# A change to a kernel

A Trainium2 kernel in Tile for eight cores. Each change is traced through the code before it is run; then its result is given, and at the end why.

## The inputs

From the reference program:

~~~python
D_MODEL = 1024
BATCH = 1
SEQ = 256
DEPTH = 2
N_A_LAYERS = DEPTH // 2
N_B_LAYERS = DEPTH - N_A_LAYERS
NORM_EPS = 1e-6
MEM_LEN = 256
MEM_HEADS = 4
MEM_HEAD_DIM = D_MODEL // 8
MEM_WIDTH = MEM_HEADS * MEM_HEAD_DIM
SSD_HEAD_DIM = 64
SSD_INNER = 3 * D_MODEL // 2
SSD_HEADS = SSD_INNER // SSD_HEAD_DIM
SSD_GROUPS = 4
SSD_STATE = 128
CONV_WIDTH = 4
SSD_CHUNK = 128
DT_MIN = 1e-3
DT_MAX = 1e-1
CONV_CH = SSD_INNER + 2 * SSD_GROUPS * SSD_STATE
A_IN_WIDTH = SSD_INNER + CONV_CH + SSD_HEADS + MEM_WIDTH
A_MIX_WIDTH = SSD_INNER + MEM_WIDTH
HEAD_DIM = 64
Q_HEADS = D_MODEL // HEAD_DIM
KV_HEADS = 4
WINDOW = 128
ATTN_BLOCK = 128
ROT_DIM = HEAD_DIM // 4
ROPE_THETA = 500000.0
Q_WIDTH = Q_HEADS * HEAD_DIM
KV_WIDTH = KV_HEADS * HEAD_DIM
B_MIX_WIDTH = Q_WIDTH + MEM_WIDTH
N_EXPERT_GROUPS = 4
EXPERTS_PER_GROUP = 8
N_EXPERTS = N_EXPERT_GROUPS * EXPERTS_PER_GROUP
TOP_K_IN_GROUP = 2
D_EXPERT = D_MODEL // 2
kernel_name = 'yoco_ssd_swa_sink_memory_hmoe'
~~~

The reference program's inputs, by name, type and shape, before any split over the cores:

~~~text
x: bfloat16 [1, 256, 1024]
mem: bfloat16 [1, 256, 1024]
a_norm_w: bfloat16 [1, 1024]
a_in_w: bfloat16 [1, 1024, 4632]
a_conv_w: bfloat16 [1, 4, 2560]
a_conv_b: bfloat16 [1, 2560]
a_dt_bias: bfloat16 [1, 24]
a_a_log: bfloat16 [1, 24]
a_d_skip: bfloat16 [1, 24]
a_gnorm_w: bfloat16 [1, 1536]
a_out_w: bfloat16 [1, 2048, 1024]
kv_norm_w: bfloat16 [1024]
w_kv: bfloat16 [1024, 512]
b_norm_w: bfloat16 [1, 1024]
b_in_w: bfloat16 [1, 1024, 1536]
b_sinks: bfloat16 [1, 16]
b_out_w: bfloat16 [1, 1536, 1024]
mem_norm_w: bfloat16 [2, 1024]
mem_w_kv: bfloat16 [2, 1024, 1024]
ffn_norm_w: bfloat16 [2, 1024]
router_group_w: bfloat16 [2, 1024, 4]
router_group_b: bfloat16 [2, 4]
router_expert_w: bfloat16 [2, 1024, 32]
router_expert_b: bfloat16 [2, 32]
w_gate: bfloat16 [2, 32, 1024, 512]
w_up: bfloat16 [2, 32, 1024, 512]
w_down: bfloat16 [2, 32, 512, 1024]
final_norm_w: bfloat16 [1024]
~~~

## The kernel

This version passes the check below.

~~~python
import math
from contextlib import ExitStack, contextmanager
import ml_dtypes
import numpy as np
import concourse.bass as bass
from concourse import mybir
BF = mybir.dt.bfloat16
F32 = mybir.dt.float32
F16 = mybir.dt.float16
I32 = mybir.dt.int32
ACT = mybir.ActivationFunctionType
ALU = mybir.AluOpType
AX = mybir.AxisListType
GROUPS = [list(range(8))]
EPS = 1e-6
CAP = 64
NEG = -30000.0
P = 128
def input_shard_spec():
    e8 = (None, ("core_a", "core_b", "hbm"), None, None)
    return {"w_gate": e8, "w_up": e8, "w_down": e8}
def _consts16():
    u = np.arange(P)[:, None]
    c = np.arange(P)[None, :]
    key = (u // 64) * 16 + u % 16
    n16, n80 = np.arange(16)[None, :], np.arange(80)[None, :]
    parts = {
        "ident": (u == c),
        "tri": (u <= c),
        "b16": (n16 == u % 16),
        "b80": (n80 == 64 * ((u // 16) % 2) + (u % 16)),
        "iota": np.broadcast_to(np.arange(1, CAP + 1)[None, :], (P, CAP)),
        "bsum": (key == key.T),
        "bsel": (key == np.arange(32)[None, :]),
        "perm": (c % 64 < 16) & (u // 64 == c // 64) & (u % 64 == (c % 64 + 8) % 16),
    }
    off, arrs, n = {}, [], 0
    for k, a in parts.items():
        off[k] = (n, a.shape[1])
        n += a.shape[1]
        arrs.append(a.astype(np.float32))
    return off, np.concatenate(arrs, 1).astype(np.float16)
def _half_consts():
    i = np.arange(8, dtype=np.float64)
    inv = 500000.0 ** (-2.0 * i / 16)
    outs_f, outs_m = [], []
    for half in range(2):
        def tab(base):
            pos = base + np.arange(P)
            ang = inv[:, None] * pos[None, :]
            cs = np.ones((64, P))
            sn = np.zeros((64, P))
            cs[0:8], cs[8:16] = np.cos(ang), np.cos(ang)
            sn[0:8], sn[8:16] = -np.sin(ang), np.sin(ang)
            return np.concatenate([cs, cs]), np.concatenate([sn, sn])
        (c0, s0), (c1, s1), (cq, sq) = tab(0), tab(P), tab(P * half)
        outs_f.append(np.concatenate([c0, c1, cq, s0, s1, sq], 1))
        t = np.arange(P)[:, None]
        s = np.arange(P)[None, :]
        causal = np.where(s <= t, 0.0, 8 * NEG)
        shut = np.full((P, P), 8 * NEG)
        outs_m.append(np.concatenate([np.where(s > t, 0.0, 8 * NEG), causal] if half else [causal, shut], 1))
    return (np.stack(outs_f).astype(np.float16),
            np.stack(outs_m).astype(np.float32).astype(ml_dtypes.bfloat16))
def kernel(tc, ins, outs):
    with ExitStack() as es:
        _body(tc, ins, outs[0], es)
def _body(tc, ins, out, es):
    nc = tc.nc
    pe, ve, ac, gp, sp = nc.tensor, nc.vector, nc.scalar, nc.gpsimd, nc.sync
    es.enter_context(nc.allow_low_precision(reason="half-precision activations"))
    cst = es.enter_context(tc.sbuf_pool(name="cst", bufs=1))
    wt = es.enter_context(tc.sbuf_pool(name="wt", bufs=1))
    ps = es.enter_context(tc.psum_pool(name="ps", bufs=1))
    wk = [None]
    pid_s = sp.partition_id()
    g_s = sp.snap(pid_s // 2)
    h_s = sp.snap(pid_s % 2)
    pid_g = gp.partition_id()
    g_g = gp.snap(pid_g // 2)
    h_g = gp.snap(pid_g % 2)
    uid = [0]
    def sb(shape, dt=F16, pool=None, tag=None, bufs=1):
        uid[0] += 1
        return (pool or wk[0]).tile(shape, dt, name=f"t{uid[0]}", tag=tag or f"t{uid[0]}", bufs=bufs)
    def psm(shape, dt=F32):
        uid[0] += 1
        return ps.tile(shape, dt, name=f"p{uid[0]}", tag="sm", bufs=4)
    def psb(shape, dt=F32):
        uid[0] += 1
        return ps.tile(shape, dt, name=f"p{uid[0]}", tag="hb", bufs=4)
    es.enter_context(tc.manual_schedule())
    phase_n = [0]
    @contextmanager
    def phase():
        phase_n[0] += 1
        with tc.sbuf_pool(name=f"ph{phase_n[0]}", bufs=1, reuse_waits="tile") as p:
            wk[0] = p
            yield
        wk[0] = None
    ph = ExitStack()
    ph.enter_context(phase())
    def next_phase():
        ph.close()
        ph.enter_context(phase())
    rx = {"rv": sb([P, 1024], pool=cst), "XT": sb([P, 8, 2, P], pool=cst), "ye": sb([P, 2, 4, 256], BF, pool=cst),
          "xe": sb([P, 2, 4, 256], pool=cst), "gt": sb([P, 2, 5], F32, pool=cst), "ry": sb([P, 2, 1024], pool=cst)}
    keys = ["rv0", "rv1", "XT", "ye"] + [f"{k}{l}" for k in ("xe", "gt", "ry") for l in range(2)]
    cc = es.enter_context(tc.collective(replica_groups=GROUPS, shared_outs=[t[:] for t in rx.values()], sems=len(keys)))
    rsem = dict(zip(keys, cc.sems))
    for key in keys:
        rx.setdefault(key, rx.get(key[:2]))
    rinc = {}
    def send(key, dst, src, **kw):
        rinc[key] = sum(cc.remote_dma_broadcast_einops(d, s, remote_sem=rsem[key], **kw) for d, s in zip(dst, src))
    def recv(key):
        cc.wait_inc(rsem[key], rinc[key], acquire=[rx[key][:]])
        return rx[key]
    coff, carr = _consts16()
    farr, marr = _half_consts()
    c16_d = nc.inline_tensor(carr, name="c16_tab")
    cf_d = nc.inline_tensor(farr, name="cf_tab")
    cm_d = nc.inline_tensor(marr, name="cm_tab")
    hi_d = nc.inline_tensor(np.array([[0], [1]], np.int32), name="hi_tab")
    hf_d = nc.inline_tensor(np.stack([np.zeros((P, 1)), np.ones((P, 1))]).astype(np.float32), name="hf_tab")
    SYNC = mybir.DependencyInfo(mybir.DependencyClass.Sync, mybir.DependencyReason.DATA)
    stream = []
    hold = [None]
    def ld(dst, src, depth=2):
        d = sp.dma_start(out=dst, in_=src)
        if len(stream) >= depth:
            tc.add_manual_dep(d.ins, stream[-depth].ins.name, SYNC, reason="bounded load queue")
        if hold[0] is not None:
            tc.add_manual_dep(d.ins, hold[0].ins.name, SYNC, reason="exchange goes first")
            hold[0] = None
        stream.append(d)
    def gate(inst):
        hold[0] = inst
    x2d = ins["x"][0]
    a_in = ins["a_in_w"][0]
    xm = sb([P, 1024], BF)
    xp = sb([P, 1024], BF)
    cc16 = sb([P, carr.shape[1]], pool=cst)
    vrA = sb([32, P], BF)
    vrB = sb([48, P], BF)
    cw = ins["a_conv_w"][0]
    cbias = ins["a_conv_b"]
    hit = sb([1, 1], I32, pool=cst)
    gp.dma_start(out=hit[:], in_=hi_d[bass.ds(h_g, 1), :])
    hft = sb([P, 1], F32, pool=cst)
    gp.dma_start(out=hft[:], in_=hf_d[bass.ds(h_g, 1), :, :].rearrange("a p c -> (a p) c"))
    ve.memset(vrA[:], 0.0)
    sp.dma_start(out=xm[:], in_=x2d[bass.ds(h_s * 128, 128), :])
    ac.dma_start(out=vrA[0:8, :], in_=ins["a_norm_w"][0].rearrange("(k p) -> k p", p=P))
    ac.dma_start(out=cc16[:, 0:256], in_=c16_d[:, 0:256])
    ac.dma_start(out=xp[:], in_=x2d[0:128, :])
    ac.dma_start(out=cc16[:, 256:], in_=c16_d[:, 256:])
    cwt = sb([4, 640], BF)
    sp.dma_start(out=cwt[:, 0:384], in_=cw[:, bass.ds(g_s * 384, 384)])
    gp.dma_start(out=cwt[:, 384:512], in_=cw[:, bass.ds(g_g * 128 + 1536, 128)])
    gp.dma_start(out=cwt[:, 512:640], in_=cw[:, bass.ds(g_g * 128 + 2048, 128)])
    gp.dma_start(out=vrA[8:11, :], in_=ins["a_gnorm_w"][0, bass.ds(g_g * 384, 384)].rearrange("(b p) -> b p", p=P))
    def kp(src):
        return src.rearrange("(k p) c -> p k c", p=P)
    def wcol(src, n, width, key):
        t = sb([P, n, width], BF, pool=wt, tag=key)
        ld(t[:], kp(src))
        return t
    w_dt = wcol(a_in[:, bass.ds(g_s * 6 + 4096, 6)], 8, 6, "w_dt")
    w_x = wcol(a_in[:, bass.ds(g_s * 384 + 1536, 384)], 8, 384, "w_x")
    w_bc = sb([P, 8, 256], BF, pool=wt, tag="w_bc")
    ld(w_bc[:, :, 0:128], kp(a_in[:, bass.ds(g_s * 128 + 3072, 128)]))
    ld(w_bc[:, :, 128:256], kp(a_in[:, bass.ds(g_s * 128 + 3584, 128)]))
    def bcast(src_row, n, np_=P):
        t = sb([np_, n], BF, pool=cst)
        gp.dma_start(out=t[:], in_=src_row.partition_broadcast(np_))
        return t
    dtb = bcast(ins["a_dt_bias"][0, bass.ds(g_g * 6, 6)], 6)
    alog = bcast(ins["a_a_log"][0, bass.ds(g_g * 6, 6)], 6)
    cbx = sb([1, 640], BF, pool=cst)
    gp.dma_start(out=cbx[:, 0:384], in_=cbias[:, bass.ds(g_g * 384, 384)])
    gp.dma_start(out=cbx[:, 384:512], in_=cbias[:, bass.ds(g_g * 128 + 1536, 128)])
    gp.dma_start(out=cbx[:, 512:640], in_=cbias[:, bass.ds(g_g * 128 + 2048, 128)])
    nhalf = sb([P, 2], F32, pool=cst)
    gp.memset(nhalf[:], -0.5)
    U = [sb([P, 259]) for _ in range(5)]
    for b in range(4):
        gp.memset(U[b][:, 0:3], 0.0)
    mem_t = [sb([P, 1024], BF, pool=cst) for i in range(2)]
    for i in range(2):
        ld(mem_t[i][:], ins["mem"][0, 128 * i:128 * i + 128, :])
    def memw_load(l):
        t = sb([P, 8, 256], BF, pool=wt, tag="memw")
        src = ins["mem_w_kv"][l]
        ld(t[:, :, 0:128], kp(src[:, bass.ds(g_s * 128, 128)]))
        ld(t[:, :, 128:256], kp(src[:, bass.ds(g_s * 128 + 512, 128)]))
        return t
    memw = [memw_load(0)]
    w_qm = wcol(a_in[:, bass.ds(g_s * 128 + 4120, 128)], 8, 128, "w_qm")
    w_z = wcol(a_in[:, bass.ds(g_s * 384, 384)], 8, 384, "w_z")
    a_out = ins["a_out_w"][0]
    w_oy = sb([P, 3, 1024], BF, pool=wt, tag="w_oy")
    ld(w_oy[:], a_out[bass.ds(g_s * 384, 384), :].rearrange("(b p) c -> p b c", p=P))
    w_om = sb([P, 1024], BF, pool=wt, tag="w_om")
    ld(w_om[:], a_out[bass.ds(g_s * 128 + 1536, 128), :])
    rw, rb = [], []
    def router_load(l):
        t = sb([P, 8, 36], BF, pool=cst)
        sp.dma_start(out=t[:, :, 0:4], in_=kp(ins["router_group_w"][l]))
        sp.dma_start(out=t[:, :, 4:36], in_=kp(ins["router_expert_w"][l]))
        rw.append(t)
    router_load(0)
    NW = 9
    moew = [[{}, {}], [{}, {}]]
    def expert_loads(l):
        for pair in range(2):
            for nm, src in (("g", ins["w_gate"]), ("u", ins["w_up"]), ("d", ins["w_down"])):
                for e in (2 * pair, 2 * pair + 1):
                    shape = [P, 4, 1024] if nm == "d" else [P, 8, 512]
                    late = nm == "d" and pair == 1
                    if late:
                        t = wk[0].tile(shape, BF, name=f"we{l}{nm}{e}", tag=f"we{e}", bufs=1)
                    else:
                        t = wt.tile(shape, BF, name=f"we{l}{nm}{e}", tag="we", bufs=NW)
                    ld(t[:], src[l, e].rearrange("(k p) f -> p k f", p=P))
                    moew[l][pair][nm, e] = t
                    yield
    eq = [expert_loads(0), expert_loads(1)]
    def load_next(l, n):
        for _ in range(n):
            next(eq[l], None)
    load_next(0, 4)
    bw = {}
    def load_b1():
        bw["q"] = wcol(ins["b_in_w"][0][:, bass.ds(g_s * 256, 256)], 8, 256, "w_z")
        bw["x"] = sb([P, 8, 256], BF, pool=wt, tag="w_bc")
        for o, src, n in ((0, ins["b_in_w"][0][:, bass.ds(g_s * 128 + 1024, 128)], 128),
                          (128, ins["w_kv"][:, bass.ds(g_s * 64, 64)], 64), (192, ins["w_kv"][:, bass.ds(g_s * 64 + 256, 64)], 64)):
            ld(bw["x"][:, :, o:o + n], kp(src))
        memw.append(memw_load(1))
    cf = sb([P, 768], pool=cst)
    swm = sb([P, 256], BF, pool=cst)
    flw = sb([P, 256], BF, pool=cst)
    def load_b2():
        ld(cf[:], cf_d[bass.ds(h_s, 1), :, :].rearrange("a p c -> (a p) c"))
        bw["m"] = sb([P, 1024], BF, pool=wt, tag="w_om")
        ld(bw["m"][:], ins["b_out_w"][0][bass.ds(g_s * 128 + 1024, 128), :])
        bw["a"] = sb([P, 2, 1024], BF, pool=wt, tag="w_qm2")
        ld(bw["a"][:], ins["b_out_w"][0][bass.ds(g_s * 256, 256), :].rearrange("(b p) c -> p b c", p=P))
        sp.dma_start(out=swm[:], in_=cm_d[bass.ds(h_s, 1), :, :].rearrange("a p c -> (a p) c"))
        router_load(1)
        for j in range(2):
            for q in range(4):
                sp.dma_start(out=flw[64 * j + 16 * q:64 * j + 16 * q + 16, :],
                             in_=ins["final_norm_w"][256 * q:256 * q + 256].partition_broadcast(16))
    VA = {"an": 0, "gw": 8}
    VB = {"mn": 0, "bn": 16, "kn": 24, "fn": 32}
    def C(name):
        o, n = coff[name]
        return cc16[:, o:o + n]
    ident, tri = C("ident"), cc16[:, coff["tri"][0]:coff["tri"][0] + 128]
    ones = sb([P, P], pool=cst)
    wband = sb([P, 256], pool=cst)
    w2 = sb([P, 256], pool=cst)
    wz = sb([P, 512], pool=cst)
    ve.memset(wz[:], 0.0)
    ve.memset(ones[:], 1.0)
    ones = ones[:]
    def warm(n):
        if n:
            t = psb([P, 512])
            for i in range(n):
                pe.matmul(t[:], wz[:, 0:128], wz[:], start=True, stop=True)
    def rstd_of(ss, n, pool=None):
        np_, w = ss.shape[0], ss.shape[1]
        ms = sb([np_, w], F32)
        ve.tensor_scalar(ms[:], ss, 1.0 / n, EPS, ALU.mult, ALU.add)
        r = sb([np_, w], F32, pool=pool)
        gp.tensor_tensor(r[:], ms[:], nhalf[0:np_, 0:w], op=ALU.pow)
        return r
    def actdummy(func):
        t = sb([1, 2], F32, pool=cst, tag="adum")
        ac.activation(t[:], wz[0:1, 0:2], func)
    warm(11)
    actdummy(ACT.Softplus)
    idb = sb([P, P], BF, pool=cst)
    ve.tensor_copy(idb[:], ident)
    ss2 = sb([P, 2], F32)
    junk = sb([P, 1024], tag="mxs", bufs=1)
    ac.activation(junk[:], xm[:], ACT.Square, accum_out=ss2[:, 1:2])
    vpsA = psm([P, 52], BF)
    pe.transpose(vpsA[:, 0:32], vrA[:], idb[0:32, 0:32])
    for b in range(5):
        pe.transpose(vpsA[:, 32 + 4 * b:36 + 4 * b], cwt[:, 128 * b:128 * b + 128], idb[0:4, 0:4])
    vA = sb([P, 52], F32, pool=cst)
    ve.tensor_copy(vA[:], vpsA[:])
    junk2 = sb([P, 1024], tag="mxs", bufs=1)
    ve.scalar_tensor_tensor(junk2[:], xp[:], 1.0, xp[:], ALU.mult, ALU.mult, accum_out=ss2[:, 0:1])
    stri = sb([P, P], pool=cst)
    neg = sb([P, P], pool=cst)
    slt = sb([P, P], pool=cst)
    bsum = sb([P, 160], F32, pool=cst)
    def derive():
        gp.tensor_copy(wband[:, 128:144], C("b16"))
        gp.tensor_copy(w2[:, 128:208], C("b80"))
        gp.tensor_tensor(slt[:], tri, ident, op=ALU.subtract)
        o = coff["bsum"][0]
        gp.tensor_copy(bsum[:], cc16[:, o:o + 160])
    xT = sb([P, 8, 256])
    r2 = rstd_of(ss2[:], 1024)
    gp.dma_start(out=vrB[0:16, :], in_=ins["mem_norm_w"].rearrange("l (k p) -> (l k) p", p=P))
    gp.dma_start(out=vrB[16:24, :], in_=ins["b_norm_w"][0].rearrange("(k p) -> k p", p=P))
    gp.dma_start(out=vrB[24:32, :], in_=ins["kv_norm_w"].rearrange("(k p) -> k p", p=P))
    gp.dma_start(out=vrB[32:48, :], in_=ins["ffn_norm_w"].rearrange("l (k p) -> (l k) p", p=P))
    gp.tensor_scalar(stri[:], tri, 0.5, None, ALU.is_lt)
    gp.tensor_scalar(neg[:], tri, 0.5, NEG, ALU.is_lt, ALU.mult)
    r_m, r_p = r2[:, 1:2], r2[:, 0:1]
    for hh in range(2):
        for t, src in ((1, xm), (0, xp)):
            tp = psm([P, 4, P], BF)
            for k in range(4):
                kk = hh * 4 + k
                pe.transpose(tp[:, k, :], src[:, 128 * kk:128 * kk + 128], idb[:])
            dst = xT[:, 4 * hh:4 * hh + 4, 128 * t:128 * t + 128]
            if t == 1:
                ve.tensor_tensor(dst, tp[:], vA[:, 4 * hh:4 * hh + 4].unsqueeze(2).to_broadcast([P, 4, P]), op=ALU.mult)
            else:
                for k in range(4):
                    ac.activation(dst[:, k, :], tp[:, k, :], ACT.Copy, scale=vA[:, 4 * hh + k:4 * hh + k + 1])
        warm(1 + hh)
    dgr = sb([P, 2, P])
    ve.tensor_scalar(dgr[:, 0, :], ident, r_p, hft[:], ALU.mult, ALU.mult)
    ve.tensor_scalar(dgr[:, 1, :], ident, r_m, None, ALU.mult)
    diag = sb([P, 5, 4, P])
    def mkdiag(b):
        if b >= 3:
            gp.tensor_tensor(diag[:, b], ident.unsqueeze(1).to_broadcast([P, 4, P]),
                             vA[:, 32 + 4 * b:36 + 4 * b].unsqueeze(2).to_broadcast([P, 4, P]), op=ALU.mult)
            return
        for j in range(4):
            c = 32 + 4 * b + j
            ve.tensor_scalar(diag[:, b, j, :], ident, vA[:, c:c + 1], None, ALU.mult)
    mkdiag(3)
    mkdiag(4)
    dps = psm([P, 2, 6])
    for t in (1, 0):
        for k in range(8):
            pe.matmul(dps[:, t, :], xT[:, k, 128 * t:128 * t + 128], w_dt[:, k, :], start=(k == 0), stop=(k == 7))
    rps = psm([P, 256])
    pe.matmul(rps[:], ones, dgr[:].rearrange("p t c -> p (t c)"), start=True, stop=True)
    rbc = sb([P, 256], F32)
    ac.copy(rbc[:], rps[:])
    dtx = sb([P, 2, 6], F32)
    for t in range(2):
        ve.scalar_tensor_tensor(dtx[:, t, :], dps[:, t, :], r2[:, t:t + 1], dtb[:], ALU.mult, ALU.add)
    dt = sb([P, 2, 6], F32)
    ac.activation(dt[:], dtx[:], ACT.Softplus)
    av = sb([P, 6], F32)
    ac.activation(av[:], alog[:], ACT.Exp)
    mkdiag(0)
    def proj(b):
        if b < 4:
            pp = psm([P, 256])
            for k in range(8):
                lhs = w_x[:, k, 128 * b:128 * b + 128] if b < 3 else w_bc[:, k, 0:128]
                pe.matmul(pp[:], lhs, xT[:, k, :], start=(k == 0), stop=(k == 7))
            ve.tensor_tensor(U[b][:, 3:259], pp[:], rbc[:], op=ALU.mult)
        else:
            pp = psm([P, 131])
            for k in range(8):
                pe.matmul(pp[:], w_bc[:, k, 128:256], xT[:, k, 125:256], start=(k == 0), stop=(k == 7))
            ve.tensor_tensor(U[4][:, 128:259], pp[:], rbc[:, 125:256], op=ALU.mult)
    proj(0)
    adt = sb([P, 2, 6], F32)
    ve.scalar_tensor_tensor(adt[:], dt[:], -1.0, av[:].unsqueeze(1).to_broadcast([P, 2, 6]), ALU.mult, ALU.mult)
    ahi = sb([P, 2, 6])
    ve.tensor_copy(ahi[:], adt[:])
    alo = sb([P, 2, 6])
    ve.tensor_tensor(alo[:], adt[:], ahi[:], op=ALU.subtract)
    mkdiag(1)
    proj(1)
    mkdiag(2)
    proj(2)
    aps = psm([P, 12])
    pe.matmul(aps[:, 0:6], tri, ahi[:, 1, :], start=True, stop=False)
    pe.matmul(aps[:, 0:6], tri, alo[:, 1, :], start=False, stop=True)
    pe.matmul(aps[:, 6:12], stri[:], ahi[:, 0, :], start=True, stop=False)
    pe.matmul(aps[:, 6:12], stri[:], alo[:, 0, :], start=False, stop=True)
    e12 = sb([P, 12], F32)
    ac.activation(e12[:], aps[:], ACT.Exp)
    nac = sb([P, 6], F32)
    ve.tensor_scalar(nac[:], aps[:, 0:6], -1.0, None, ALU.mult)
    sps = [psb([P, 512]) for _ in range(2)]
    for hh in range(2):
        for h3 in range(3):
            h = 3 * hh + h3
            o = sps[hh][:, 128 * h3:128 * h3 + 128]
            pe.matmul(o, ahi[:, 1, h:h + 1].to_broadcast([P, P]), tri, start=True, stop=False)
            pe.matmul(o, alo[:, 1, h:h + 1].to_broadcast([P, P]), tri, start=False, stop=False)
            pe.matmul(o, ident, neg[:], start=False, stop=True)
    E = sb([P, 6, P])
    def expE(h):
        ac.activation(E[:, h, :], sps[h // 3][:, 128 * (h % 3):128 * (h % 3) + 128], ACT.Exp, bias=nac[:, h:h + 1])
    def silu2(dst, src, scale=0.5):
        n = src.shape[-1]
        t = sb([P, n], F32, tag=f"sl{n}", bufs=2)
        ac.activation(t[:], src, ACT.Tanh, scale=scale)
        ve.scalar_tensor_tensor(dst, t[:], 1.0, src, ALU.add, ALU.mult)
    xc = [None, None]
    def xconv(t):
        pp = psm([P, 384])
        for b in range(3):
            o = pp[:, 128 * b:128 * b + 128]
            for j in range(4):
                pe.matmul(o, U[b][:, 128 * t + j:128 * t + j + 128], diag[:, b, j, :], start=(j == 0), stop=False)
            pe.matmul(o, ones[0:1, :], cbx[:, 128 * b:128 * b + 128], start=False, stop=True)
        xx = sb([P, 6, 64])
        silu2(xx[:].rearrange("p h d -> p (h d)"), pp[:])
        xc[t] = xx
    vpsB = psm([P, 48], BF)
    pe.transpose(vpsB[:], vrB[:], idb[0:48, 0:48])
    vB_ = sb([P, 48], F32, pool=cst)
    ve.tensor_copy(vB_[:], vpsB[:])
    def VC(key, i=0, n=8):
        return vB_[:, VB[key] + i:VB[key] + i + n]
    def mem_T(l):
        mT = sb([P, 8, 256], pool=cst, tag="mT")
        for i in range(2):
            for hh in range(2):
                tp = psm([P, 4, P], BF)
                for k in range(4):
                    kk = hh * 4 + k
                    pe.transpose(tp[:, k, :], mem_t[i][:, 128 * kk:128 * kk + 128], idb[:])
                dst = mT[:, 4 * hh:4 * hh + 4, 128 * i:128 * i + 128]
                if hh == 0 or i == 1:
                    ve.tensor_tensor(dst, tp[:], VC("mn", 8 * l + 4 * hh, 4).unsqueeze(2).to_broadcast([P, 4, P]), op=ALU.mult)
                else:
                    for k in range(4):
                        c = VB["mn"] + 8 * l + 4 + k
                        ac.activation(dst[:, k, :], tp[:, k, :], ACT.Copy, scale=vB_[:, c:c + 1])
        return mT
    def mem_kv(l, mT):
        kp_ = psm([P, 256])
        for k in range(8):
            pe.matmul(kp_[:], memw[l][:, k, 0:128], mT[:, k, :], start=(k == 0), stop=(k == 7))
        kT = sb([P, 256], pool=cst)
        ve.tensor_tensor(kT[:], kp_[:], mrbc[:], op=ALU.mult)
        vp = psm([P, 2, P])
        for i in range(2):
            for k in range(8):
                pe.matmul(vp[:, i, :], mT[:, k, 128 * i:128 * i + 128], memw[l][:, k, 128:256], start=(k == 0), stop=(k == 7))
        vm = sb([P, 2, P], pool=cst)
        for i in range(2):
            ac.activation(vm[:, i, :], vp[:, i, :], ACT.Copy, scale=mr[:, i:i + 1])
        return kT, vm
    mss = sb([P, 2], F32)
    for i in range(2):
        jm = sb([P, 1024], tag="mxs", bufs=1)
        ac.activation(jm[:], mem_t[i][:], ACT.Square, accum_out=mss[:, i:i + 1])
    mr = rstd_of(mss[:], 1024, cst)
    dsk = bcast(ins["a_d_skip"][0, bass.ds(g_g * 6, 6)], 6)
    x32 = sb([32, 1024], BF, pool=cst)
    for j in range(2):
        gp.dma_start(out=x32[16 * j:16 * j + 16, :], in_=x2d[bass.ds(pid_g * 16 + 128 * j, 16), :])
    gp.memset(wband[:], 0.0)
    gp.memset(w2[:], 0.0)
    derive()
    proj(3)
    proj(4)
    mT0 = mem_T(0)
    dgm = sb([P, 2, P])
    for i in range(2):
        ve.tensor_scalar(dgm[:, i, :], ident, mr[:, i:i + 1], None, ALU.mult)
    xconv(1)
    mps = psm([P, 256])
    pe.matmul(mps[:], ones, dgm[:].rearrange("p t c -> p (t c)"), start=True, stop=True)
    mrbc = sb([P, 256], F32, pool=cst)
    ac.copy(mrbc[:], mps[:])
    BT = sb([P, 256])
    pp = psm([P, 256])
    for j in range(4):
        pe.matmul(pp[:], diag[:, 3, j, :], U[3][:, j:j + 256], start=(j == 0), stop=False)
    pe.matmul(pp[:], cbx[:, 384:512], ones[0:1, :].unsqueeze(1).to_broadcast([1, 2, P]), start=False, stop=True)
    silu2(BT[:], pp[:])
    dh = sb([P, 6], F32)
    ve.tensor_scalar(dh[:], dsk[:], 0.5, None, ALU.mult)
    CT = sb([P, P])
    pp = psm([P, P])
    for j in range(4):
        pe.matmul(pp[:], diag[:, 4, j, :], U[4][:, 128 + j:256 + j], start=(j == 0), stop=False)
    pe.matmul(pp[:], cbx[:, 512:640], ones[0:1, :], start=False, stop=True)
    silu2(CT[:], pp[:])
    for h in range(3):
        expE(h)
    xconv(0)
    cps = psm([P, 2, P])
    for t in range(2):
        pe.matmul(cps[:, t, :], BT[:, 128 * t:128 * t + 128], CT[:], start=True, stop=True)
    CB = sb([P, 2, P])
    ac.activation(CB[:], cps[:], ACT.Copy, scale=0.125)
    xdt = sb([P, 6, 64])
    gp.tensor_tensor(xdt[:], xc[1][:], dt[:, 1, :].unsqueeze(2).to_broadcast([P, 6, 64]), op=ALU.mult)
    xD = sb([P, 6, 64])
    gp.tensor_tensor(xD[:], xc[1][:], dh[:].unsqueeze(2).to_broadcast([P, 6, 64]), op=ALU.mult)
    for h in range(3, 6):
        expE(h)
    w1 = sb([P, 6], F32)
    ve.scalar_tensor_tensor(w1[:], e12[:, 6:12], hft[:], dt[:, 0, :], ALU.mult, ALU.mult)
    xs1 = sb([P, 6, 64])
    ve.tensor_tensor(xs1[:], xc[0][:], w1[:].unsqueeze(2).to_broadcast([P, 6, 64]), op=ALU.mult)
    M = sb([P, 6, P])
    ve.tensor_tensor(M[:], E[:], CB[:, 1, :].unsqueeze(1).to_broadcast([P, 6, P]), op=ALU.mult)
    kv0 = mem_kv(0, mT0)
    zp = psm([P, 384])
    for k in range(8):
        pe.matmul(zp[:], xT[:, k, 128:256], w_z[:, k, :], start=(k == 0), stop=(k == 7))
    rh = sb([P, 1], F32)
    ve.tensor_scalar(rh[:], r_m, 0.5, None, ALU.mult)
    def mem_scores(qT, kT):
        s = psm([P, 256])
        pe.matmul(s[:], qT, kT[:], start=True, stop=True)
        sc = 128 ** -0.5
        nm = sb([P, 1], F32)
        ve.tensor_reduce(nm[:], s[:], axis=AX.X, op=ALU.max, negate=True)
        nms = sb([P, 1], F32)
        ve.tensor_scalar(nms[:], nm[:], sc, None, ALU.mult)
        pr = sb([P, 256], F32, tag="mpr")
        sm = sb([P, 1], F32)
        ac.activation(pr[:], s[:], ACT.Exp, scale=sc, bias=nms[:], accum_out=sm[:])
        return pr, sm
    def mem_norm(pr, sm):
        ri = sb([P, 1], F32)
        ve.reciprocal(ri[:], sm[:])
        pn = sb([P, 256], tag="mpn")
        ve.tensor_scalar(pn[:], pr[:], ri[:], None, ALU.mult)
        return pn
    def mem_out(pn, vm):
        tp = psm([P, 2, P], F16)
        for i in range(2):
            pe.transpose(tp[:, i, :], pn[:, 128 * i:128 * i + 128], ident)
        pT = sb([P, 2, P], tag="mpT")
        ve.tensor_copy(pT[:], tp[:])
        o = psm([P, P])
        for i in range(2):
            pe.matmul(o[:], vm[:, i, :], pT[:, i, :], start=(i == 0), stop=(i == 1))
        mo = sb([P, P], tag="mo")
        ac.copy(mo[:], o[:])
        return mo
    qp = psm([P, P])
    for k in range(8):
        pe.matmul(qp[:], w_qm[:, k, :], xT[:, k, 128:256], start=(k == 0), stop=(k == 7))
    qmT = sb([P, P])
    ve.tensor_tensor(qmT[:], qp[:], rbc[:, 128:256], op=ALU.mult)
    mpr = mem_scores(qmT[:], kv0[0])
    zt = sb([P, 384], F32)
    ac.activation(zt[:], zp[:], ACT.Tanh, scale=rh[:])
    yo = psm([P, 6, 64])
    pe.matmul(yo[:].rearrange("p h d -> p (h d)"), CB[:, 0, :], xs1[:].rearrange("p h d -> p (h d)"), start=True, stop=True)
    yd = psm([P, 6, 64])
    for h in range(6):
        pe.matmul(yd[:, h, :], M[:, h, :], xdt[:, h, :], start=True, stop=False)
        pe.matmul(yd[:, h, :], ident, xD[:, h, :], start=False, stop=True)
    mpn = mem_norm(*mpr)
    y1 = sb([P, 6, 64], F32)
    ve.tensor_tensor(y1[:], yo[:], e12[:, 0:6].unsqueeze(2).to_broadcast([P, 6, 64]), op=ALU.mult)
    y2 = sb([P, 384], F32)
    ve.tensor_tensor(y2[:], y1[:].rearrange("p h d -> p (h d)"), yd[:].rearrange("p h d -> p (h d)"), op=ALU.add)
    zs = sb([P, 384])
    ve.scalar_tensor_tensor(zs[:], zt[:], 1.0, zp[:], ALU.add, ALU.mult)
    y3 = sb([P, 384])
    ve.scalar_tensor_tensor(y3[:], y2[:], r_m, zs[:], ALU.mult, ALU.mult)
    moA = mem_out(mpn, kv0[1])
    ssy = sb([P, 1], F32)
    jy = sb([P, 384])
    ac.activation(jy[:], y3[:], ACT.Square, scale=0.5, accum_out=ssy[:])
    ry = rstd_of(ssy[:], 384)
    rys = sb([P, 1], F32)
    yT = sb([P, 3, P])
    tpy = psm([P, 3, P], F16)
    for b in range(3):
        pe.transpose(tpy[:, b, :], y3[:, 128 * b:128 * b + 128], ident)
    ve.tensor_tensor(yT[:], tpy[:], vA[:, VA["gw"]:VA["gw"] + 3].unsqueeze(2).to_broadcast([P, 3, P]), op=ALU.mult)
    ve.tensor_scalar(rys[:], ry[:], 0.5, None, ALU.mult)
    snk = bcast(ins["b_sinks"][0, bass.ds(g_g * 4, 4)], 4)
    for l in range(2):
        t = sb([32, 36], BF, pool=cst)
        gp.dma_start(out=t[:, 0:4], in_=ins["router_group_b"][l].partition_broadcast(32))
        gp.dma_start(out=t[:, 4:36], in_=ins["router_expert_b"][l].partition_broadcast(32))
        rb.append(t)
    msb = sb([P, 1024], F32)
    pa = sb([P, 1024])
    mps_ = [psb([P, 512]) for _ in range(2)]
    for n in range(2):
        pe.matmul(mps_[n][:], moA[:], w_om[:, 512 * n:512 * n + 512], start=True, stop=True)
        ac.copy(msb[:, 512 * n:512 * n + 512], mps_[n][:])
    yps = [psb([P, 512]) for _ in range(2)]
    for n in range(2):
        sl = slice(512 * n, 512 * n + 512)
        for b in range(3):
            pe.matmul(yps[n][:], yT[:, b, :], w_oy[:, b, sl], start=(b == 0), stop=(b == 2))
        last = ve.scalar_tensor_tensor(pa[:, sl], yps[n][:], rys[:], msb[:, sl], ALU.mult, ALU.add)
    gate(last)
    def add_res(hp, h_in):
        h = sb([P, 256], F32, pool=cst)
        ve.tensor_tensor(h[:], hp[:], h_in[:], op=ALU.add)
        h16 = sb([P, 256], pool=cst, tag="h16")
        ac.copy(h16[:], h[:])
        return h, h16
    def sumsq(h):
        junk = sb([P, 256], tag="hj")
        ss = sb([P, 1], F32)
        ve.scalar_tensor_tensor(junk[:], h[:], 1.0, h[:], ALU.mult, ALU.mult, accum_out=ss[:])
        return ss
    def rstd_a(h):
        ss = sumsq(h)
        bp = psm([P, 1])
        pe.matmul(bp[:], bsum[:, 0:128], ss[:], start=True, stop=True)
        return rstd_of(bp[:], 1024)
    def add_res0(hp):
        h = sb([P, 256], F32, pool=cst)
        ve.tensor_copy(h[:], hp[:])
        h16 = sb([P, 256], pool=cst, tag="h16")
        ac.copy(h16[:], hp[:])
        return h, h16
    def mixer_rs(pa, h_in):
        key = "rv0" if h_in is None else "rv1"
        rv = rx[key]
        send(key, [rv[:]], [pa[:]], rearrange="R (S p) f -> S (R p) f")
        recv(key)
        warm(6)
        hp = psm([P, 256])
        if h_in is None:
            for q in range(4):
                pe.matmul(hp[:], w2[0:32, 128 - 16 * q:256 - 16 * q], x32[:, 256 * q:256 * q + 256], start=(q == 0), stop=False)
        for q in range(4):
            pe.matmul(hp[:], w2[:, 128 - 16 * q:256 - 16 * q], rv[:, 256 * q:256 * q + 256],
                      start=(q == 0 and h_in is not None), stop=(q == 3))
        return add_res0(hp) if h_in is None else add_res(hp, h_in)
    last_t2 = [None]
    def trans2(src):
        tp = psm([P, 2, P], F16)
        for b in range(2):
            pe.transpose(tp[:, b, :], src[:, 128 * b:128 * b + 128], ident)
        t = sb([P, 2, P], tag="trA")
        for b in range(2):
            last_t2[0] = (ac.copy if b else ve.tensor_copy)(t[:, b, :].rearrange("f (q j p) -> f q j p", q=4, j=2),
                                               tp[:, b, :].rearrange("f (j q p) -> f q j p", j=2, q=4))
        return t
    def overflow(l, key, gt, xe, yacc):
        H2 = 96
        io2 = sb([P, H2], tag="io2")
        oh2, og2 = sb([P, 2, H2], tag="oh2"), sb([P, 2, H2], tag="og2")
        xg2 = sb([P, 8, H2], tag="xg2")
        gT2 = sb([H2, 2, P], tag="gT2")
        wg2 = [sb([P, 8, P], BF, tag=f"wg2{z}") for z in range(2)]
        wd2 = sb([P, 512], BF, tag="wd2")
        sg2, he2 = sb([P, H2], F32, tag="sg2"), sb([P, 4, H2], tag="he2")
        yx2 = sb([H2, 512], tag="yx2")
        for c in range(2):
            for m in range(0, H2, 32):
                ve.tensor_scalar(io2[:, m:m + 32], C("iota")[:, 0:32], float(CAP + H2 * c + m), None, ALU.add)
            for e in range(4):
                for j in range(2):
                    ve.tensor_scalar(oh2[:, j], io2[:], key[:, j, e:e + 1], gt[:, j, 4:5], ALU.is_equal, ALU.mult)
                    ve.tensor_scalar(og2[:, j], io2[:], key[:, j, e:e + 1], gt[:, j, e:e + 1], ALU.is_equal, ALU.mult)
                for k in range(8):
                    g2 = psm([P, H2])
                    for j in range(2):
                        pe.matmul(g2[:], xe[:, j, k // 2, 128 * (k % 2):128 * (k % 2) + 128], oh2[:, j], start=(j == 0), stop=(j == 1))
                    q = VB["fn"] + 8 * l + k
                    ve.tensor_scalar(xg2[:, k, :], g2[:], vB_[:, q:q + 1], None, ALU.mult)
                t2 = psm([H2, 2, P], F16)
                for j in range(2):
                    pe.transpose(t2[:, j, :], og2[:, j], ident)
                ve.tensor_copy(gT2[:], t2[:])
                for f in range(4):
                    fs = slice(128 * f, 128 * f + 128)
                    ds = []
                    for w, src in zip(wg2, (ins["w_gate"], ins["w_up"])):
                        gp.dma_start(out=w[:], in_=src[l, e][:, fs].rearrange("(k p) c -> p k c", p=P))
                        d = psm([P, H2])
                        for k in range(8):
                            pe.matmul(d[:], w[:, k, :], xg2[:, k, :], start=(k == 0), stop=(k == 7))
                        ds.append(d)
                    ac.activation(sg2[:], ds[0][:], ACT.Silu)
                    ve.tensor_tensor(he2[:, f], sg2[:], ds[1][:], op=ALU.mult)
                for n in range(2):
                    sl = slice(512 * n, 512 * n + 512)
                    acc = psm([H2, 512])
                    for f in range(4):
                        gp.dma_start(out=wd2[:], in_=ins["w_down"][l, e][128 * f:128 * f + 128, sl])
                        pe.matmul(acc[:], he2[:, f], wd2[:], start=(f == 0), stop=(f == 3))
                    ve.tensor_copy(yx2[:], acc[:])
                    for j in range(2):
                        pe.matmul(yacc[j][n][:], gT2[:, j], yx2[:], start=(c == 0 and e == 0), stop=False)
    def moe(l, h, h16):
        xe, gt = rx[f"xe{l}"], rx[f"gt{l}"]
        send(f"xe{l}", [xe[:, j] for j in range(2)], [h16[64 * j:64 * j + 64, :] for j in range(2)],
             repeat="R (q p) f -> S (R p) q f", sizes={"q": 4})
        ss = sumsq(h)
        xt = trans2(h16)
        sp_ = psm([32, 1])
        pe.matmul(sp_[:], bsum[:, 128:160], ss[:], start=True, stop=True)
        r32 = rstd_of(sp_[:], 1024)
        lp = psm([32, 36])
        for q in range(4):
            for b in range(2):
                pe.matmul(lp[:], xt[:, b, 32 * q:32 * q + 32], rwf[l][:, 2 * q + b, :], start=(q == 0 and b == 0), stop=(q == 3 and b == 1))
        gts = sb([32, 8, 5], F32, tag="gts")
        gp.tensor_copy(gts[:, :, 4:5], r32[:].unsqueeze(1).to_broadcast([32, 8, 1]))
        lg = sb([32, 36], F32, tag="lg")
        ve.scalar_tensor_tensor(lg[:], lp[:], r32[:], rb[l][:], ALU.mult, ALU.add)
        gm = sb([32, 1], F32, tag="gm")
        ve.tensor_reduce(gm[:], lg[:, 0:4], axis=AX.X, op=ALU.max)
        pen = sb([32, 4], F32, tag="pen")
        ve.tensor_scalar(pen[:], lg[:, 0:4], gm[:], -1e30, ALU.is_lt, ALU.mult)
        ml = sb([32, 4, 8], F32, tag="ml")
        ve.tensor_tensor(ml[:], lg[:, 4:36].rearrange("p (g e) -> p g e", g=4), pen[:].unsqueeze(2).to_broadcast([32, 4, 8]), op=ALU.add)
        mlf = ml[:].rearrange("p g e -> p (g e)")
        m8 = sb([32, 8], F32, tag="m8")
        ve.max(m8[:], mlf)
        ed = sb([32, 32], F32, tag="ed")
        ve.tensor_scalar(ed[:], mlf, m8[:, 0:1], None, ALU.subtract)
        ee = sb([32, 32], F32, tag="ee")
        ac.activation(ee[:], ed[:], ACT.Exp)
        gd = sb([32, 4], F32, tag="gd")
        ve.tensor_scalar(gd[:], lg[:, 0:4], gm[:], None, ALU.subtract)
        ge = sb([32, 4], F32, tag="ge")
        gs = sb([32, 1], F32, tag="gs")
        ac.activation(ge[:], gd[:], ACT.Exp, accum_out=gs[:])
        se = sb([32, 32], F32, tag="se")
        ssum = sb([32, 1], F32, tag="ssum")
        ve.scalar_tensor_tensor(se[:], mlf, m8[:, 1:2], ee[:], ALU.is_ge, ALU.mult, accum_out=ssum[:])
        den = sb([32, 1], F32, tag="den")
        ve.tensor_tensor(den[:], ssum[:], gs[:], op=ALU.mult)
        rec = sb([32, 1], F32, tag="rec")
        ve.reciprocal(rec[:], den[:])
        gate(ve.tensor_scalar(gts[:, :, 0:4], se[:].rearrange("p (s e) -> p s e", s=8), rec[:], None, ALU.mult))
        load_next(l, 12)
        if l == 0:
            load_b1()
        gflat = gts[:].rearrange("p s e -> p (s e)")
        send(f"gt{l}", [gt[:, j, :] for j in range(2)], [gflat[16 * j:16 * j + 16, :] for j in range(2)],
             rearrange="R p (S e) -> S (R p) e")
        recv(f"gt{l}")
        recv(f"xe{l}")
        warm(11)
        mk = sb([P, 2, 4], tag="mk")
        ve.tensor_scalar(mk[:], gt[:, :, 0:4], 0.0, None, ALU.is_gt)
        pp = psm([P, 3, 4])
        pe.matmul(pp[:, 0, :], slt[:], mk[:, 0, :], start=True, stop=True)
        pe.matmul(pp[:, 1, :], ones, mk[:, 0, :], start=True, stop=False)
        pe.matmul(pp[:, 1, :], slt[:], mk[:, 1, :], start=False, stop=True)
        pe.matmul(pp[:, 2, :], ones, mk[:, 0, :], start=True, stop=False)
        pe.matmul(pp[:, 2, :], ones, mk[:, 1, :], start=False, stop=True)
        warm(3)
        key = sb([P, 2, 4], F32, tag="key")
        ve.scalar_tensor_tensor(key[:], pp[:, 0:2], 1.0, mk[:], ALU.add, ALU.mult)
        oh = sb([P, 2, 4, CAP], tag="oh")
        og = sb([P, 2, 4, CAP], tag="og")
        for j in range(2):
            for e in range(4):
                ve.tensor_scalar(oh[:, j, e, :], C("iota"), key[:, j, e:e + 1], gt[:, j, 4:5], ALU.is_equal, ALU.mult)
                gp.tensor_scalar(og[:, j, e, :], C("iota"), key[:, j, e:e + 1], gt[:, j, e:e + 1], ALU.is_equal, ALU.mult)
        xg = sb([P, 8, 4 * CAP], tag="xg")
        big = sb([1, 1], F32, tag="big")
        ve.tensor_reduce(big[:], pp[0:1, 2, :], axis=AX.X, op=ALU.max)
        flag = sb([1, 1], I32, tag="flag")
        ve.tensor_scalar(flag[:], big[:], float(CAP) + 0.5, None, ALU.is_gt)
        gps_ = [(psb if k % 2 else psm)([P, 256]) for k in range(8)]
        for j in range(2):
            for k in range(8):
                pe.matmul(gps_[k][:], xe[:, j, k // 2, 128 * (k % 2):128 * (k % 2) + 128],
                          oh[:, j].rearrange("p e c -> p (e c)"), start=(j == 0), stop=(j == 1))
        for k in range(8):
            c = VB["fn"] + 8 * l + k
            if k % 2 == 0:
                ve.tensor_scalar(xg[:, k, :], gps_[k][:], vB_[:, c:c + 1], None, ALU.mult)
            else:
                ac.activation(xg[:, k, :], gps_[k][:], ACT.Copy, scale=vB_[:, c:c + 1])
        ENG = [mybir.EngineType.PE, mybir.EngineType.DVE, mybir.EngineType.Activation, mybir.EngineType.Pool]
        over = nc.values_load(flag[0:1, 0:1], engines=ENG, min_val=0, max_val=1,
                              skip_runtime_bounds_check_because="a comparison gives 0 or 1")
        over = {e: over for e in ENG}
        tc.switch_hint(over, 2, label=f"over{l}")
        yacc = [[psb([P, 512]) for _ in range(2)] for _ in range(2)]
        gT = sb([P, 2, 2, P], tag="gT")
        hes, hTs, yxs, sgs, pus = {}, {}, {}, {}, {}
        def up(pr, nm):
            d = psm([P, 512])
            for k in range(8):
                for i in range(2):
                    e = 2 * pr + i
                    pe.matmul(d[64 * i:64 * i + 64, :], xg[:, k, CAP * e:CAP * e + CAP], moew[l][pr][nm, e][:, k, :],
                              start=(k == 0), stop=(k == 7))
            if nm == "g":
                sgs[pr] = sb([P, 512], F32, tag="sg", bufs=2)
                ac.activation(sgs[pr][:], d[:], ACT.Silu)
            else:
                hes[pr] = sb([P, 512], tag="he", bufs=2)
                ve.tensor_tensor(hes[pr][:], sgs[pr][:], d[:], op=ALU.mult)
        def turn(pr):
            tp = psm([P, 4, P], F16)
            for f in range(4):
                pe.transpose(tp[:, f, :], hes[pr][:, 128 * f:128 * f + 128], ident)
            hTs[pr] = sb([P, 4, P], tag="heT", bufs=2)
            ve.tensor_copy(hTs[pr][:], tp[:])
        def down(pr, ns=(0, 1)):
            if 0 in ns:
                yxs[pr] = sb([P, 1024], tag="yx", bufs=2)
            for n in ns:
                dp = psm([P, 512])
                for f in range(4):
                    for i in range(2):
                        e = 2 * pr + i
                        pe.matmul(dp[64 * i:64 * i + 64, :], hTs[pr][:, f, 64 * i:64 * i + 64],
                                  moew[l][pr]["d", e][:, f, 512 * n:512 * n + 512], start=(f == 0), stop=(f == 3))
                (ac.copy if n else ve.tensor_copy)(yxs[pr][:, 512 * n:512 * n + 512], dp[:])
        def scatter(pr, n, first):
            for j in range(2):
                pe.matmul(yacc[j][n][:], gT[:, pr, j, :], yxs[pr][:, 512 * n:512 * n + 512], start=first, stop=(pr == 1))
        up(0, "g")
        up(0, "u")
        gps = psm([P, 2, 2, P], F16)
        for p2 in range(2):
            for j in range(2):
                pe.transpose(gps[:, p2, j, :], og[:, j, 2 * p2:2 * p2 + 2, :].rearrange("p e c -> p (e c)"), ident)
        ac.copy(gT[:], gps[:])
        for arm in tc.Switch(over, 2, hint=f"over{l}"):
            if arm:
                overflow(l, key, gt, xe, yacc)
            up(1, "g")
            turn(0)
            up(1, "u")
            down(0)
            turn(1)
            scatter(0, 0, not arm)
            scatter(0, 1, not arm)
            down(1, (0,))
            down(1, (1,))
            scatter(1, 0, False)
            scatter(1, 1, False)
        ys = [sb([P, 1024], tag=f"ysb{j}") for j in range(2)]
        rvs = [rx[f"ry{l}"][:, j] for j in range(2)]
        for n in range(2):
            for j in range(2):
                last = (ac.copy if j else ve.tensor_copy)(ys[j][:, 512 * n:512 * n + 512], yacc[j][n][:])
        gate(last)
        actdummy(ACT.Exp)
        if l == 0:
            load_b2()
        send(f"ry{l}", rvs, [t[:] for t in ys], rearrange="R (S p) f -> S (R p) f")
        recv(f"ry{l}")
        if l == 0:
            fold_b()
            warm(8)
        else:
            warm(6)
        hp = psm([P, 256])
        for j in range(2):
            for q in range(4):
                o = 64 * j + 16 * q
                pe.matmul(hp[:], wband[:, 128 - o:256 - o], rvs[j][:, 256 * q:256 * q + 256],
                          start=(j == 0 and q == 0), stop=(j == 1 and q == 3))
        return hp
    rwf = []
    fw = {}
    def fold_b():
        fw["q"] = sb([P, 8, 256], pool=wt, tag="w_x")
        fw["x"] = sb([P, 8, 256], pool=wt, tag="w_oy")
        ve.tensor_tensor(fw["q"][:], bw["q"][:], VC("bn").unsqueeze(2).to_broadcast([P, 8, 256]), op=ALU.mult)
        ve.tensor_tensor(fw["x"][:, :, 0:128], bw["x"][:, :, 0:128], VC("bn").unsqueeze(2).to_broadcast([P, 8, 128]), op=ALU.mult)
        gp.tensor_tensor(fw["x"][:, :, 128:256], bw["x"][:, :, 128:256], VC("kn").unsqueeze(2).to_broadcast([P, 8, 128]), op=ALU.mult)
    def fold_router(l):
        t = sb([P, 8, 36], pool=cst)
        gp.tensor_tensor(t[:], rw[l][:], VC("fn", 8 * l).unsqueeze(2).to_broadcast([P, 8, 36]), op=ALU.mult)
        rwf.append(t)
    fold_router(0)
    load_next(0, 2)
    h1, h1b = mixer_rs(pa, None)
    next_phase()
    h2, h2b = add_res(moe(0, h1, h1b), h1)
    next_phase()
    rh2 = rstd_a(h2)
    xr = sb([P, 256], tag="xnA")
    ve.tensor_scalar(xr[:], h2[:], rh2[:], None, ALU.mult)
    xrT = trans2(xr)
    gate(last_t2[0])
    load_next(1, 5)
    XT = rx["XT"]
    send("XT", [XT[:]], [xrT[:]], repeat="R f b c -> S f R b c")
    kv1 = mem_kv(1, mem_T(1))
    nsn, sn = sb([P, 4], F32), sb([P, 4], F32)
    ve.tensor_copy(sn[:].rearrange("p (a b) -> p a b", a=2), snk[:].rearrange("p (b a) -> p a b", a=2))
    ve.tensor_scalar(nsn[:], sn[:], -1.0, None, ALU.mult)
    h_v = nc.values_load(hit[0:1, 0:1], engines=[mybir.EngineType.DVE], min_val=0, max_val=1,
                         skip_runtime_bounds_check_because="the table holds 0 and 1")
    recv("XT")
    xq = sb([P, 2, 4, 8, 16])
    for b in range(2):
        ve.tensor_copy(xq[:, b], XT[:, :, b, :].rearrange("f r (q c) -> f q r c", q=4)[:, :, :, bass.ds(h_v * 16, 16)])
    def every(k):
        return XT[:, :, k % 2, 32 * (k // 2):32 * (k // 2) + 32].rearrange("f r (t c) -> f t r c", t=2)
    def own(k):
        return xq[:, k % 2, k // 2].rearrange("f r c -> f (r c)")
    ka = psm([P, 256])
    for k in range(8):
        for i in range(2):
            pe.matmul(ka[64 * i:64 * i + 64, :], fw["x"][:, k, 128:192], every(k), start=(k == 0), stop=(k == 7))
    k16 = sb([P, 256])
    ac.copy(k16[:], ka[:])
    qa = psm([P, 2, P])
    for b in range(2):
        for k in range(8):
            pe.matmul(qa[:, b, :], fw["q"][:, k, 128 * b:128 * b + 128], own(k), start=(k == 0), stop=(k == 7))
    q16 = sb([P, 2, P])
    ac.copy(q16[:], qa[:])
    kr = psb([P, 256])
    pe.matmul(kr[:], C("perm"), k16[:], start=True, stop=True)
    k1, k2, kT = (sb([P, 256], F32 if z < 2 else F16) for z in range(3))
    ve.tensor_tensor(k1[:], ka[:], cf[:, 0:256], op=ALU.mult)
    ve.tensor_tensor(k2[:], kr[:], cf[:, 384:640], op=ALU.mult)
    ve.tensor_tensor(kT[:], k1[:], k2[:], op=ALU.add)
    qp = psm([P, P])
    for k in range(8):
        pe.matmul(qp[:], fw["x"][:, k, 0:128], own(k), start=(k == 0), stop=(k == 7))
    qmB = sb([P, P])
    ac.copy(qmB[:], qp[:])
    qr = psb([P, 2, P])
    pe.matmul(qr[:].rearrange("p t c -> p (t c)"), C("perm"), q16[:].rearrange("p t c -> p (t c)"), start=True, stop=True)
    qt = [sb([P, 2, P]) for _ in range(2)]
    for t, src, o in ((qt[0], qa, 256), (qt[1], qr, 640)):
        ve.tensor_tensor(t[:], src[:], cf[:, o:o + 128].unsqueeze(1).to_broadcast([P, 2, P]), op=ALU.mult)
    vtp = psm([64, 256])
    for k in range(8):
        pe.matmul(vtp[:], fw["x"][:, k, 192:256], every(k), start=(k == 0), stop=(k == 7))
    vT = sb([64, 256])
    ac.copy(vT[:], vtp[:])
    vp = psm([P, 2, 64], F16)
    for t in range(2):
        pe.transpose(vp[:, t, :], vT[:, 128 * t:128 * t + 128], ident[0:64, 0:64])
    vB = sb([P, 2, 64])
    ac.copy(vB[:], vp[:])
    mprB = mem_scores(qmB[:], kv1[0])
    sc = 64 ** -0.5
    sps_ = [psb([P, 2, 256]) for _ in range(2)]
    for b in range(2):
        for i in range(2):
            ro = 64 * i
            pe.matmul(sps_[i][:, b, :], ident, swm[:], start=True, stop=False)
            for z in range(2):
                pe.matmul(sps_[i][:, b, :], qt[z][ro:ro + 64, b, :], kT[ro:ro + 64, :], start=False, stop=(z == 1))
    warm(4)
    pr_ = [sb([P, 2, 256]) for _ in range(2)]
    sm, sx, nx = (sb([P, 4], F32) for _ in range(3))
    mx = sb([P, 4], F32)
    for i in range(2):
        sl = slice(2 * i, 2 * i + 2)
        ve.tensor_reduce(mx[:, sl], sps_[i][:], axis=AX.X, op=ALU.max, negate=True)
        ve.scalar_tensor_tensor(nx[:, sl], mx[:, sl], sc, nsn[:, sl], ALU.mult, ALU.min)
        for b in range(2):
            ac.activation(pr_[i][:, b, :], sps_[i][:, b, :], ACT.Exp, scale=sc, bias=nx[:, 2 * i + b:2 * i + b + 1],
                          accum_out=sm[:, 2 * i + b:2 * i + b + 1])
    mpnB = mem_norm(*mprB)
    sd = sb([P, 4], F32)
    ve.tensor_tensor(sd[:], sn[:], nx[:], op=ALU.add)
    ac.activation(sx[:], sd[:], ACT.Exp)
    moB = mem_out(mpnB, kv1[1])
    dn, ri = sb([P, 4], F32), sb([P, 4], F32)
    ve.tensor_tensor(dn[:], sm[:], sx[:], op=ALU.add)
    ve.reciprocal(ri[:], dn[:])
    op = psm([P, 2, P])
    oT = sb([P, 2, P])
    pn = [sb([P, 2, 256]) for _ in range(2)]
    tps = [psm([P, 2, 2, P], F16) for _ in range(2)]
    pTs = [sb([P, 2, 2, P]) for _ in range(2)]
    for i in range(2):
        for b in range(2):
            ve.tensor_scalar(pn[i][:, b, :], pr_[i][:, b, :], ri[:, 2 * i + b:2 * i + b + 1], None, ALU.mult)
            for t in range(2):
                pe.transpose(tps[i][:, t, b, :], pn[i][:, b, 128 * t:128 * t + 128], ident)
    ve.tensor_copy(pTs[0][:], tps[0][:])
    ac.copy(pTs[1][:], tps[1][:])
    yps = [psb([P, 512]) for _ in range(2)]
    for n in range(2):
        pe.matmul(yps[n][:], moB[:], bw["m"][:, 512 * n:512 * n + 512], start=True, stop=False)
    for i in range(2):
        for t in range(2):
            pe.matmul(op[64 * i:64 * i + 64].rearrange("d b c -> d (b c)"), vB[:, t, :], pTs[i][:, t].rearrange("p b c -> p (b c)"),
                      start=(t == 0), stop=(t == 1))
    warm(1)
    ve.tensor_copy(oT[0:64], op[0:64])
    ac.copy(oT[64:128], op[64:128])
    pb = sb([P, 1024])
    for n in range(2):
        sl = slice(512 * n, 512 * n + 512)
        for b in range(2):
            pe.matmul(yps[n][:], oT[:, b, :], bw["a"][:, b, sl], start=False, stop=(b == 1))
        last = (ac.copy if n else ve.tensor_copy)(pb[:, sl], yps[n][:])
    gate(last)
    fold_router(1)
    load_next(1, 2)
    h3, h3b = mixer_rs(pb, h2)
    next_phase()
    h4, _ = add_res(moe(1, h3, h3b), h3)
    rf = rstd_a(h4)
    yf = sb([P, 256], BF, tag="yf")
    ve.scalar_tensor_tensor(yf[:], h4[:], rf[:], flw[:], ALU.mult, ALU.mult)
    ye = rx["ye"]
    send("ye", [ye[:, j] for j in range(2)], [yf[64 * j:64 * j + 64, :] for j in range(2)],
         repeat="R (q p) f -> S (R p) q f", sizes={"q": 4})
    recv("ye")
    for j in range(2):
        (sp if j else ac).dma_start(out=out[0, 128 * j:128 * j + 128, :], in_=ye[:, j].rearrange("t q f -> t (q f)"))
    ph.close()
~~~

## The check

Each version is built for the chip and then run in the instruction-level simulator with its race detector on. The run must end, and the outputs must be finite and agree with the reference within bounds. A version can fail by a data race, a semaphore race, a deadlock, NaN or inf, wrong values, a read of memory that it has not written, or a refusal by the build. The simulator fills memory that was never written with NaN and refuses most reads of bytes that still belong to an earlier tile. Tile gives a tile its slot at its first write; tiles of one tag take their slots in the order in which the code first writes them, while other ready work may be reordered; a deadlock over slots is found when the kernel is built.

## Change 1, to the kernel above

~~~diff
--- before.py
+++ after.py
@@ -803,7 +803,6 @@
             tp = psm([P, 4, P], F16)
             for f in range(4):
                 pe.transpose(tp[:, f, :], hes[pr][:, 128 * f:128 * f + 128], ident)
-            hTs[pr] = sb([P, 4, P], tag="heT", bufs=2)
             ve.tensor_copy(hTs[pr][:], tp[:])
         def down(pr, ns=(0, 1)):
             if 0 in ns:
@@ -819,6 +818,8 @@
         def scatter(pr, n, first):
             for j in range(2):
                 pe.matmul(yacc[j][n][:], gT[:, pr, j, :], yxs[pr][:, 512 * n:512 * n + 512], start=first, stop=(pr == 1))
+        for pr in range(2):
+            hTs[pr] = sb([P, 4, P], tag="heT", bufs=2)
         up(0, "g")
         up(0, "u")
         gps = psm([P, 2, 2, P], F16)
@@ -826,20 +827,20 @@
             for j in range(2):
                 pe.transpose(gps[:, p2, j, :], og[:, j, 2 * p2:2 * p2 + 2, :].rearrange("p e c -> p (e c)"), ident)
         ac.copy(gT[:], gps[:])
+        up(1, "g")
+        turn(0)
+        up(1, "u")
         for arm in tc.Switch(over, 2, hint=f"over{l}"):
             if arm:
                 overflow(l, key, gt, xe, yacc)
-            up(1, "g")
-            turn(0)
-            up(1, "u")
             down(0)
             turn(1)
             scatter(0, 0, not arm)
             scatter(0, 1, not arm)
-            down(1, (0,))
-            down(1, (1,))
-            scatter(1, 0, False)
-            scatter(1, 1, False)
+        down(1, (0,))
+        down(1, (1,))
+        scatter(1, 0, False)
+        scatter(1, 1, False)
         ys = [sb([P, 1024], tag=f"ysb{j}") for j in range(2)]
         rvs = [rx[f"ry{l}"][:, j] for j in range(2)]
         for n in range(2):
~~~

### Trace

1. The hunks.
   - Hunk 1: `turn` loses its own `hTs[pr] = sb([P, 4, P], tag="heT", bufs=2)`. This is SBUF tag `heT`.
   - Hunk 2: both `hTs` tiles are made by a loop before `up(0, "g")`.
   - Hunk 3a: `up(1, "g")`, `turn(0)` and `up(1, "u")` go ahead of the Switch. They touch tags `sm`, `sg`, `he`, `heT` and the pair-1 gate and up weights.
   - Hunk 3b: the arms keep `overflow`, `down(0)`, `turn(1)` and `scatter(0, ...)`.
   - Hunk 3c: `down(1, ...)` and `scatter(1, ...)` come once, after the Switch. They touch `yx`, `sm`, the four `yacc` banks and the late `d` weights.

2. Names, and who writes them first. `turn(0)` reads `hes[0]`, made and written in `up(0, "u")`, which runs earlier. `turn(1)` in either arm reads `hes[1]`, written by `up(1, "u")` ahead of the Switch. `up(1, "u")` reads `sgs[1]`, set by `up(1, "g")`. After the Switch `down(1, (0,))` makes `yxs[1]` because 0 is in `ns`; `down(1, (1,))` reuses it. The new `for pr in range(2)` binds `pr` in `moe`, but `up`, `turn`, `down` and `scatter` take `pr` as a parameter. No name is missing.

3. Does making both `heT` tiles early hold slots wrongly? A slot is taken at the first write. The writes come as `hTs[0]` in `turn(0)`, then `hTs[1]` in `turn(1)`. That is two tiles over two slots, in the order of creation. The old code made two per arm. Size per partition is 4·128·2 = 1024 bytes per tile under the same tag and `bufs`, so space is unchanged.

4. `hTs[1]` is a single tile whose first write lies inside an arm, is written in both arms, and is read after the join by `down(1, ...)`. Can a read after the join see unwritten bytes? `for arm in tc.Switch(over, 2, ...)` traces both arms, and each calls `turn(1)` unconditionally, so whichever arm executes fills all 4·128 columns. The new Python object issue is also closed: `turn` no longer rebinds `hTs[1]`, so the address read after the join is the one both arms write. Had `turn` still made the tile, the last arm's object would be read after arm 0 ran; hunk 1 removes that.

5. Is the dependency across the join ordered? The writer is DVE's `ve.tensor_copy(hTs[pr][:], tp[:])` in an arm and the reader is PE's matmul outside it. `yacc` has the same shape: `yacc = [[psb([P, 512]) ...` stands before the Switch, is first written in either arm and is read after it by the `ys` copies. There Tile must join PE's progress for DVE and ACT; here DVE's for PE. Dependencies are tracked per tile and the semaphores are Tile's. The internals of the join are not printed, which leaves some uncertainty.

6. Does `yx` turn over properly? Each arm makes its own `yxs[0]` in `down(0)` and reads it in that arm's two scatters. After the loop `yxs[0]` names arm 1's tile, but nothing after the join reads it. `yxs[1]` takes a slot of the tag's two after the join; if it lands on an earlier tile's slot, its write waits for that tile's scatter readers, as any reuse does. No read of a stale object follows.

7. PSUM slots for `sm`, four buffers. The run before the Switch is now: `d`(0,g), `d`(0,u), `gps`, `d`(1,g), `tp`(0), `d`(1,u). The fifth needs the first one's slot, which `ac.activation(sgs[pr][:], d[:], ACT.Silu)` releases; the sixth needs the second's, released by the `he` product. Neither release waits on something later. In arm 0 come `dp`, `dp`, `tp`; after the join, `dp`, `dp`. Each has a reader immediately after it. In `overflow` at most the two `ds` tiles are live together beside a short-lived one. No slot cycle appears. Tag `hb` is held by four `yacc` tiles after the four odd `gps_` are read into `xg`; nothing moved uses `psb`.

8. Accumulation in `yacc`. With `arm` 0: `scatter(0, n, True)` gives `start` for j = 0 and j = 1, each into its own bank `yacc[j][n]`. After the join `scatter(1, n, False)` adds. With `arm` 1: `overflow` starts each bank at `c == 0 and e == 0`, adds for the other seven (c, e) pairs, then `scatter(0, n, False)` adds, and `scatter(1, n, False)` adds after the join. By the Trainium skill's PSUM page a matmul without `first_mm` adds where the written bit is set; `first_mm` covers the whole bank, and the four accumulators own separate banks. The columns 0 to 511 and partitions 0 to 127 match, and `stop` still falls on the pair-1 matmul. The four terms are each added once on either path.

9. Do weight loads deadlock now that pair 1 is read earlier? Tag `we` has `NW = 9` slots; a layer uses ten: g0, g1, u0, u1, d0, d1, g2, g3, u2, u3. In layer 0 the tenth, u3, needs g0's slot, whose readers are `up(0, "g")`, ahead of `up(1, "u")`. Layer 1's loads g0, g1, u0, u1, d0 then want slots that layer 0's tiles leave. d0 and d1 of layer 0 are read in `down(0)`, still in the arms and before those loads are needed. d2 and d3 sit in the phase pool under `we2` and `we3`, and are read only by `down(1, ...)` now. SP is not in `ENG`, so the load queue stays outside the Switch. The load chain waits on no moved reader.

10. Operand legality. `hes`, `hTs` and `yxs` are F16 and the PSUM transposes stay F16; the matmul tile rows `64 * i` are unchanged. No GpSimd instruction was added. `up(1, ...)` reads `xg`, written before `values_load`. `og` and `gT` are untouched. `overflow` still reads `key`, `gt`, `xe`, none overwritten by moved code.

11. Weighing. Every moved read has its write before it on both paths, sums are complete, and slots advance. The riskiest access is `down(1, ...)` reading `hTs[1]` after the join; the lines that close it are the single hoisted `sb(...)`, `turn(1)` in each arm, and Tile's tracking across the Switch, as the `yacc` reads show. The remaining doubt lies in how the builder treats an SBUF tile shared by two arms. The forecast is a pass.

Verdict before the run: it passes the check (chance of passing: 80 in 100).

### Result

The version passed the check.

## Why change 1 passed

A near version read memory that it had not written, or went out of bounds:

~~~text
concourse.bass_interp.WorkerFailure: Worker process crashed during simulation: 1 (exit code 1), 2 (exit code 1), 3 (exit code 1), 4 (exit code 1), 5 (exit code 1), 6 (exit code 1), 7 (exit code 1), 8 (exit code 1)
Worker 1 raised RuntimeError: Attempt to read data for sbuf tensor t401_2315 (id: 191) accessed memory that's potentially conflicting with
- t233_1050 (line 85, id: 178)
(The other workers' errors are in this exception's `raised`, and on stderr.)
~~~

From that version to this one:

~~~diff
--- before.py
+++ after.py
@@ -804,5 +804,4 @@
             for f in range(4):
                 pe.transpose(tp[:, f, :], hes[pr][:, 128 * f:128 * f + 128], ident)
-            hTs[pr] = sb([P, 4, P], tag="heT", bufs=2)
             ve.tensor_copy(hTs[pr][:], tp[:])
         def down(pr, ns=(0, 1)):
@@ -820,4 +819,6 @@
             for j in range(2):
                 pe.matmul(yacc[j][n][:], gT[:, pr, j, :], yxs[pr][:, 512 * n:512 * n + 512], start=first, stop=(pr == 1))
+        for pr in range(2):
+            hTs[pr] = sb([P, 4, P], tag="heT", bufs=2)
         up(0, "g")
         up(0, "u")
~~~

The riskiest place is `hTs[1]`: written by `turn(1)` inside whichever arm executes, then read by `down(1, (0,))` and `down(1, (1,))` after the join. The line that keeps it right is `hTs[pr] = sb([P, 4, P], tag="heT", bufs=2)`, which now stands once, before the Switch. Both arms write that one tile, so the reader's tile holds data on either path.

The near version differs only in having that line inside `turn`. Tracing both arms then made two tiles, and the Python name kept the second arm's. `down(1, ...)` read that tile, though the first arm had run and written another.

The message names `t401` as read and `t233` as the conflicting tile. The `uid` count fits. From the first arm's `hTs[1]` to the second arm's, `overflow` takes 11 tiles plus 8 rounds of 19 (8 `g2`, 1 `t2`, 8 `d`, 2 `acc`), which is 163. Then come `yx`, two `dp`, one `tp` and the new tile: 168, and 401 − 233 = 168.

The two arms' `yxs[0]` lie 168 apart as well, but counting every tile of the near version from the start of `_body` puts the first arm's `hTs[1]` at 233. So `t233` is the first arm's tile, whose bytes the read met. The rule comes from the code's name binding and the message's refusal of bytes that belong to another tile. What the near version would do on a chip was not run.

The trace in hindsight. The forecast was right. Step 4 decided it. It followed `hTs[1]` across the join and said that, had `turn` still made the tile, "the last arm's object would be read after arm 0 ran". The near version's run shows just that.

One sentence of step 9 was false: "The load chain waits on no moved reader." Some of layer 1's loads take the slots of layer 0's `g2` and `g3`, which the moved `up(1, "g")` reads, and some take those of layer 0's `u2` and `u3`, which the moved `up(1, "u")` reads. The slip did no harm, since the change moves those readers earlier.

The recount agrees: 1024 bytes per `heT` tile, nine `we` slots for ten tiles a layer, and seven further (c, e) pairs in `overflow`.

Step 5 rested partly on the join's unprinted internals. The pass settles, for the simulated run, that a tile written in an arm and read after the join is ordered. The `overflow` path is not shown by that run.

To carry over. When work is moved out of a Switch's arms but still reads a tile that the arms write, check that the tile is made once before the Switch; if each arm makes its own, the name after the loop is the last traced arm's tile, whichever arm ran.
